# A change to a kernel

A Trainium2 kernel in Tile. Each change is traced through the code before it is run; then its result is given, and at the end why.

## The inputs

From the reference program:

~~~python
D_MODEL = 1024
BATCH = 1
SEQ = 256
DEPTH = 2
N_HEADS = 16
HEAD_DIM = D_MODEL // N_HEADS
D_FF = ((8 * D_MODEL // 3 + 127) // 128) * 128
CONV_WIDTH = 3
CHUNK = 64
Q_BLOCK = 128
N_A_LAYERS = DEPTH // 2
N_B_LAYERS = DEPTH - N_A_LAYERS
RMS_EPS = 1e-6
FORGET_BIAS = 3.0
N_MIXERS = 2
N_ATTN_LAYERS = (DEPTH + 1) // 2
N_REC_LAYERS = DEPTH // 2
HEAD_DIM_2 = 64
N_HEADS_2 = D_MODEL // HEAD_DIM_2
N_KV_HEADS = 2
GROUP = N_HEADS_2 // N_KV_HEADS
ATTN_WIDTH = N_HEADS_2 * HEAD_DIM_2
KV_WIDTH = N_KV_HEADS * HEAD_DIM_2
ATTN_IN = 2 * ATTN_WIDTH + 2 * KV_WIDTH
WINDOW = 128
ATTN_BLOCK = 128
ROPE_THETA = 500000.0
ROPE_DIM = HEAD_DIM_2 // 4
REC_HEADS = 8
REC_KEY_DIM = 128
REC_VALUE_DIM = D_MODEL // REC_HEADS
FORGET_DIM = REC_HEADS * REC_KEY_DIM
REC_WIDTH = REC_HEADS * REC_VALUE_DIM
REC_IN = 2 * FORGET_DIM + 2 * REC_WIDTH
REC_CHUNK = 32
NORM_EPS = 1e-6
_drawn_inputs = setup_inputs
def setup_inputs(seed=0):
    out = dict(first_inputs(seed))
    for name, value in second_inputs(seed + 1).items():
        if name != "x":
            out[name + "_2"] = value
    return out
def setup_inputs(seed=0):
    import zlib
    import numpy as np
    out = dict(_drawn_inputs(seed))
    spreads = {}
    factors = {'pre_norm_w_2': 3.141,
     'post_norm_w_2': 4.831,
     'attn_sinks_2': 5.254,
     'rec_lb_logits_2': 2.802,
     'rec_gnorm_w_2': 27.207,
     'attn_b_out_2': 8.0}
    for name, (base, spread) in spreads.items():
        noise = np.random.default_rng([zlib.crc32(name.encode()), seed]).standard_normal(out[name].shape)
        drawn = base * np.exp(spread * noise) if base else spread * noise
        out[name] = __import__('jax').numpy.asarray(drawn.astype(out[name].dtype))
    for name, factor in factors.items():
        out[name] = (out[name] * factor).astype(out[name].dtype)
    return out
~~~

## The kernel

This version passes the check below. Parts that the changes do not touch are left out, as marked.

~~~python
from contextlib import ExitStack
import numpy as np
import concourse.bass as bass
import concourse.tile as tile
from concourse import mybir
from concourse._compat import with_exitstack
F32 = mybir.dt.float32
F32R = mybir.dt.float32r
BF16 = mybir.dt.bfloat16
U8 = mybir.dt.uint8
I32 = mybir.dt.int32
AF = mybir.ActivationFunctionType
ALU = mybir.AluOpType
AX = mybir.AxisListType
P = 128
T = 256
D = 1024
KC = D // P
H = 16
DH = 64
DFF = 2816
NFF = DFF // P
EPS = 1e-6
NEG = -1.0e30
PCOLS = {}
_off = 0
for _n, _w in (
    ("sb_pre", 8), ("sb_post", 8), ("kv_g", 8), ("fox_pre", 8), ("fox_post", 8),
    ("ffn_pre0", 8), ("ffn_pre1", 8), ("ffn_post0", 8), ("ffn_post1", 8),
    ("pre2_0", 8), ("pre2_1", 8), ("post2_0", 8), ("post2_1", 8), ("b_out", 8),
    ("lg0", 8), ("lg1", 8), ("bq", 8), ("bz", 8), ("bk", 1), ("bv", 1),
    ("gn", 1), ("sinks", 16), ("b_f", 1),
    ("cw0", 4 * 2 * NFF), ("cw1", 4 * 2 * NFF),
):
    PCOLS[_n] = (_off, _w)
    _off += _w
NPAR = _off
LEVELS = (1, 2, 4, 8, 16, 32, 64)
@with_exitstack
def tile_model(
    ctx: ExitStack, tc, x_t, par, pos, cf, cb, cm,
    w_qkv, w_o, w_kv, w_f, w_fq, w_fo, w_up, w_dn, w_ain, w_aout, w_rin, w_rout,
    out, dbg=None,
):
    nc = tc.nc
    V, S, G, PE = nc.vector, nc.scalar, nc.gpsimd, nc.tensor
    const = ctx.enter_context(tc.tile_pool(name="const", bufs=1))
    wraw = ctx.enter_context(tc.tile_pool(name="wraw", bufs=3))
    wspl = ctx.enter_context(tc.tile_pool(name="wspl", bufs=7))
    big = ctx.enter_context(tc.tile_pool(name="big", bufs=2))
    tmp = ctx.enter_context(tc.tile_pool(name="tmp", bufs=2))
    psum = ctx.enter_context(tc.tile_pool(name="psum", bufs=8, space=bass.MemoryType.PSUM))
    def bank(shape=(P, 2, T)):
        return psum.tile(list(shape), F32, tag="b", name="bank")
    def act_set(dt, name):
        return big.tile([P, KC, T], dt, tag="set", name=name, bufs=6)
    def t2(name, shape=(P, 2, T), dt=F32):
        return tmp.tile(list(shape), dt, tag="t2", name=name, bufs=16)
    hx = big.tile([P, KC, T], F32, tag="h", name="hx", bufs=2)
    pt = const.tile([P, NPAR], F32, name="pt")
    cft = const.tile([P, 4 * P + 2], F32, name="cft")
    cbt = const.tile([P, 9 * P + H], BF16, name="cbt")
    cmt = const.tile([P, 8, P], U8, name="cmt")
    rc, rs, rcq, rsq = [const.tile([P, T], F32, name=n) for n in ("rc", "rs", "rcq", "rsq")]
    wfh = const.tile([P, KC, H], F32R, name="wfh")
    wfl = const.tile([P, KC, H], F32R, name="wfl")
    mhalf = const.tile([P, 1], F32, name="mhalf")
    warm = const.tile([P, T], BF16, name="warm")
    NP0 = 160
    def first_loads():
        nc.scalar.dma_start(pt[:, 0:NP0], par[:, 0:NP0])
        raws = feed.start()
        for q in range(4):
            nc.sync.dma_start(hx[:, 2 * q:2 * q + 2], x_t[:, 2 * q:2 * q + 2])
            for i in range(2):
                c = slice(q * 512, q * 512 + 512)
                (nc.scalar if q == 0 and i == 0 else nc.sync).dma_start(raws[i][:, c], srcs[i][:, c])
        V.memset(mhalf, -0.5)
        V.memset(warm, 1.0)
    def more_loads():
        nc.sync.dma_start(cft, cf)
        feed.load()
        nc.sync.dma_start(pt[:, NP0:], par[:, NP0:])
        stage = act_set(F32, "stage").rearrange("p c t -> p (c t)")
        nc.sync.dma_start(stage[:, 0:9 * P + H], cb)
# ... lines 86 to 90 left out
        def casts():
            V.tensor_copy(cbt, stage[:, 0:9 * P + H])
# ... lines 93 to 96 left out
    ident = cft[:, 0:P]
# ... lines 98 to 102 left out
    identb = cbt[:, 0:P]
    m_strict = cbt[:, P:2 * P]
    m_causal = cbt[:, 2 * P:3 * P]
    m_gqa = cbt[:, 3 * P:6 * P]
    m_fox = cbt[:, 6 * P:9 * P]
    sel = cbt[:, 9 * P:9 * P + H]
    def pc(name, i=0, n=1):
        o, w = PCOLS[name]
        return pt[:, o + i:o + i + n]
# ... lines 112 to 118 left out
    def ffn_srcs(layer):
        r, d = [], 0
        for j in range(NFF):
            r.append(w_up[layer, j])
            if j >= 5 and j % 2 == 1:
                r.append(w_dn[layer, d])
# ... lines 125 to 138 left out
    class Feed:
        def __init__(self):
# ... lines 141 to 146 left out
            self.done = set()
            self.late = None
        def load(self):
            while self.loaded < NG and self.loaded < self.split // 2 + NR and self.late is None:
# ... lines 151 to 162 left out
        def quarter(self, q):
            for i in range(2):
                p, c = 2 * i + q // 2, slice(q % 2 * 512, q % 2 * 512 + 512)
                raw = self.raw[i][:, q * 512:q * 512 + 512]
                S.copy(self.hi[p][:, c], raw)
                V.tensor_tensor(self.lo[p][:, c], raw, self.hi[p][:, c].bitcast(F32), op=ALU.subtract)
            self.split = q + 1
        def flush(self):
            if self.late is not None:
# ... lines 172 to 174 left out
        def pump(self, n=1):
            for _ in range(n):
# ... lines 177 to 179 left out
                if i >= NG or (p >= NH and (p - NH) not in self.done):
# ... lines 181 to 185 left out
                S.copy(self.hi[p], raw)
# ... lines 187 to 192 left out
        def need(self, p):
# ... lines 194 to 197 left out
            if self.late is not None and self.late[0] == p:
                self.flush()
    feed = Feed()
    class Gran:
# ... lines 202 to 213 left out
        def end(self, half):
            feed.done.add(2 * self.i + half)
    class Lazy:
        def __init__(self, f):
            self.f, self.v = f, None
        def __call__(self):
            if self.v is None:
                self.v = self.f()
            return self.v
    def mm3(o, wh, wl, ah, al, first, last, tok=False, part=None):
        ps = [(wh, ah), (wl, ah), (wh, al)]
        for i in {None: (0, 1, 2), 0: (0, 1), 1: (2,)}[part]:
            w, x_ = ps[i][::-1] if tok else ps[i]
            PE.matmul(o, w, x_, start=(first and i == 0), stop=(last and i == 2), skip_group_check=True)
    def cols_unit(gr, bk, a, j, k, tok, part=None):
        def f():
            wh, wl = gr.get(k)
            ah, al = a
            c = slice(j * P, (j + 1) * P)
# ... lines 233 to 240 left out
    def cols(a, tok=False, then=None):
        gr, bk = Gran(KC), Lazy(bank)
        us = [cols_unit(gr, bk, a, j, k, tok) for k in range(KC) for j in range(2)]
        if then is not None:
            us.append(lambda: then(bk()))
        return us
    def cols_outer(a, toks):
        gs = [(Gran(KC), Lazy(bank)) for _ in toks]
        per = [[cols_unit(gr, bk, a, j, k, tok, part) for part in range(2)
                for (gr, bk), tok in zip(gs, toks) for j in range(2)] for k in range(KC)]
        return per, [bk for _, bk in gs]
    def rows_unit(gr, acc, kk, c, act, first, last):
        def f():
            wh, wl = gr.get(kk)
            ah, al = act
            cs = slice(c * P, (c + 1) * P)
# ... lines 257 to 268 left out
    def spread(us, fs, step=2):
        step = min(step, len(us) // max(len(fs), 1))
        assert step > 0
        r = []
        for i, u in enumerate(us):
            r.append(u)
            if i % step == step - 1 and i // step < len(fs):
                r.append(fs[i // step])
        return r
    cnt = [0]
    def run(units, slots=(), pool=0):
        n, m, done = len(units), len(slots), 0
        for i, u in enumerate(units):
            while done < m and done * n <= i * m:
                for f in slots[done]:
                    f()
                done += 1
            u()
            cnt[0] += 1
            feed.pool = pool - i
            if cnt[0] % 4 == 0:
                feed.pump()
        feed.pool = 0
        for sl in slots[done:]:
            for f in sl:
                f()
    def pipeline(items, stride, offs, start=lambda i: 0):
        m = len(items) - 1
        slots = [[] for _ in range(start(m) + m * stride + offs[max(len(st) for st in items) - 1] + 1)]
        for i, st in enumerate(items):
            for s, f in enumerate(st):
                slots[start(i) + i * stride + offs[s]].append(f)
        return slots
    def place(slots, n, unit, stages, step=1):
        at = -(-(unit + 1) * len(slots) // n)
# ... lines 304 to 311 left out
    class SumSq:
        def __init__(self):
            self.run, self.tail, self.b = None, [], None
        def add(self, src, bias=0.0, tail=False):
# ... lines 316 to 343 left out
        G.tensor_tensor(r, r, mhalf.to_broadcast([P, n]), op=ALU.pow)
# ... lines 345 to 351 left out
    def enter(chunk, gains, toks, table=None, before=None):
        sets = [(act_set(F32R, "ah"), act_set(F32R, "al")) for _ in gains]
        per, bks = cols_outer(sets[0], toks)
# ... lines 355 to 385 left out
        sl = [[], [lambda: ssq.cols(True)], [inv], [], [rows_mm], [lambda: V.tensor_copy(rstd, box[0])]]
# ... lines 387 to 389 left out
    def leave(h, acc, last_units, g, bias=None, last=False):
# ... lines 391 to 410 left out
        if last:
            rs_ = tmp.tile([P, T], F32, tag="rstd", name="rb", bufs=2)
            S.copy(rs_, rb)
            for E, c, n in ((V, 0, 2), (G, 2, 1), (V, 3, 2), (G, 5, 1), (V, 6, 1), (V, 7, 1)):
                c = slice(c, c + n)
                t = t2("rt", (P, n, T))
                rr = (rs_ if E is G else rb).rearrange("p (o t) -> p o t", o=1).to_broadcast([P, n, T])
                E.tensor_tensor(t, hn[:, c], rr, op=ALU.mult)
                E.tensor_tensor(t, t, h[:, c], op=ALU.add)
                (nc.scalar if E is G else nc.sync).dma_start(out[:, c], t)
            return
        keep_warm(WARM[1])
        def chunk(c):
            t = tmp.tile([P, T], F32, tag="rt", name="rt", bufs=2)
            V.tensor_tensor(t, hn[:, c], rb, op=ALU.mult)
            V.tensor_tensor(hn[:, c], t, h[:, c], op=ALU.add)
            return hn[:, c]
        return hn, chunk
    def bc2(r):
        return r.rearrange("p (o t) -> p o t", o=1).to_broadcast([P, 2, T])
    def split2(src, hi, lo):
        S.copy(hi, src)
        V.tensor_tensor(lo, src, hi.bitcast(F32), op=ALU.subtract)
    def split_stages(src, hi, lo):
        return [lambda: S.copy(hi, src()),
                lambda: V.tensor_tensor(lo, src(), hi.bitcast(F32), op=ALU.subtract)]
    def acc_banks():
        return [bank() for _ in range(4)]
    dbgs = [0]
    def debug(h):
        if dbg is not None:
# ... lines 442 to 447 left out
    def rope_angles():
        ang, n = t2("ang", (P, T)), t2("rn", (P, T))
        def s0():
            V.tensor_copy(ang, rcq.bitcast(I32))
            V.tensor_scalar(ang, ang, invf, None, op0=ALU.mult)
            V.tensor_scalar(n, ang, float(1 / (2 * np.pi)), MAGIC, op0=ALU.mult, op1=ALU.add)
        def s1():
            V.tensor_scalar(n, n, MAGIC, None, op0=ALU.subtract)
            V.scalar_tensor_tensor(rs, n, -TWO_PI_1, ang, op0=ALU.mult, op1=ALU.add)
            V.scalar_tensor_tensor(rs, n, -TWO_PI_2, rs, op0=ALU.mult, op1=ALU.add)
        def s2():
            V.scalar_tensor_tensor(rs, n, -TWO_PI_3, rs, op0=ALU.mult, op1=ALU.add)
# ... lines 460 to 462 left out
        def s4():
            V.tensor_scalar(rc, rc, -1.0, float(np.pi / 2), op0=ALU.mult, op1=ALU.add)
# ... lines 465 to 470 left out
        V.tensor_scalar(rs, rs, rsgn, None, op0=ALU.mult)
        V.tensor_scalar(rcq, rc, 0.125, None, op0=ALU.mult)
        V.tensor_scalar(rsq, rs, 0.125, None, op0=ALU.mult)
# ... lines 474 to 476 left out
    def lower_bounds():
        w = tmp.tile([P, 8, KC], F32, tag="lb", name="lb", bufs=1)
        l0, l1 = pc("lg0", 0, 8), pc("lg1", 0, 8)
# ... lines 480 to 483 left out
        def s1():
            S.activation(w[:, 1:3], w[:, 1:3], AF.Exp)
        def s2():
            V.tensor_tensor(w[:, 3], w[:, 1], w[:, 2], op=ALU.add)
            V.reciprocal(w[:, 3], w[:, 3])
# ... lines 489 to 491 left out
        def s4():
            V.tensor_tensor(w[:, 4], w[:, 1], w[:, 2], op=ALU.add)
            V.tensor_tensor(w[:, 4], w[:, 4], w[:, 1], op=ALU.subtract)
        def s5():
            V.tensor_scalar(w[:, 5], w[:, 4], -1.0, 1.0, op0=ALU.mult, op1=ALU.add)
# ... lines 497 to 503 left out
        def s8():
            for src, dst in ((w[:, 4], lbA), (w[:, 5], lbC)):
                V.tensor_tensor(dst, dst, src, op=ALU.add)
# ... lines 507 to 509 left out
    def pv(heads):
        b = bank((P, T))
        for s in range(2):
            for i, (v, w) in enumerate(heads):
                PE.matmul(b[64 * i:64 * i + 64, s * P:T], v(s), w()[:, s * T:(s + 1) * T - s * P], start=(s == 0),
                          stop=(s == 1), skip_group_check=True)
        return b
    def stick(h, chunk):
        (a,), rstd, rcol, (bq, bk), sl = enter(chunk, ["sb_pre"], [False, False], LOGEXP, feed.quarter)
        oh, ol = act_set(F32R, "oh"), act_set(F32R, "ol")
        Q, K, W, OB, pair = {}, {}, {}, {}, {}
        def ev_q(g, b):
            Q[g] = t2("q")
            V.scalar_tensor_tensor(Q[g], b, 0.125, bc2(rstd), op0=ALU.mult, op1=ALU.mult)
        def ev_k(g, b):
            K[g] = t2("k")
            V.tensor_tensor(K[g], b, bc2(rstd), op=ALU.mult)
        def ev_v(g, b):
            W[g] = t2("v")
            for tt in range(2):
                S.activation(W[g][:, tt], b[:, tt], AF.Copy, scale=rcol()[:, tt:tt + 1])
        n = T + P
        def head(g, c, hh):
            o = 64 * hh
            st = {}
            def z_mm():
                ks, qs = K[g][o:o + 64, c], Q[g][o:o + 64, c]
                z = st["z"] = bank((P, 512))
                PE.matmul(z[:, 0:T], ks[:, 0:P], qs, start=True, stop=False, skip_group_check=True)
                PE.matmul(z[:, T:n], ks[:, P:T], qs[:, P:T], start=False, stop=False, skip_group_check=True)
                PE.matmul(z[:, 0:P], identb, m_strict, start=False, stop=False, skip_group_check=True)
                PE.matmul(z[:, T:n], identb, m_strict, start=False, stop=True, skip_group_check=True)
            def softplus():
                e = st["e"] = t2("e", (P, n))
                S.activation(e, st["z"][:, :n], AF.Abs)
                S.activation(e, e, AF.Exp, scale=-1.0)
                S.activation(e, e, AF.Ln, bias=1.0)
            def softplus2():
                sp = st["sp"] = t2("sp", (P, n))
                V.scalar_tensor_tensor(sp, st["z"][:, :n], 0.0, st["e"], op0=ALU.max, op1=ALU.add)
            def later_mm():
                z, sp = st["z"], st["sp"]
                PE.matmul(z[:, 0:T], negtri, sp[:, 0:T], start=False, stop=False, skip_group_check=True)
                PE.matmul(z[:, P:T], negone, sp[:, T:n], start=False, stop=False, skip_group_check=True)
                PE.matmul(z[:, T:n], negtri, sp[:, T:n], start=False, stop=True, skip_group_check=True)
            def weights():
                at = st["at"] = t2("at", (P, n))
                S.activation(at, st["z"][:, :n], AF.Exp)
            pair.setdefault((g, c), []).append((lambda s: W[g][:, s, c * P + o:c * P + o + 64], lambda: st["at"]))
            def pv_mm():
                OB[g, c] = pv(pair[g, c])
            r = [z_mm, softplus, softplus2, later_mm, weights]
            return r + ([pv_mm] + split_stages(lambda: OB[g, c], oh[:, 2 * g + c], ol[:, 2 * g + c]) if hh else [])
        run(cols(a, True, lambda b: ev_v(0, b)), sl + [[lambda: ev_q(0, bq)], [lambda: ev_k(0, bk)], [casts], []])
        acc = Lazy(acc_banks)
        kcs = [(oh[:, c], ol[:, c]) for c in range(KC)]
        us = []
        for g in range(1, 4):
            us += (cols(a, False, lambda b, g=g: ev_q(g, b)) + cols(a, False, lambda b, g=g: ev_k(g, b))
                   + cols(a, True, lambda b, g=g: ev_v(g, b)))
        for i in range(3):
            us += rows(acc, kcs[2 * i:2 * i + 2], i == 0)
        heads = [head(g, c, hh) for g in range(4) for c in range(2) for hh in range(2)]
        slots = pipeline(heads, 5, (0, 1, 3, 5, 6, 8, 9, 10))
        slots[20].append(later)
        for i, f in enumerate(lower_bounds() + rope_angles()):
            slots[28 + i].append(f)
        slots[-1].append(rope_sines)
        run(us, slots, len(us) - 16)
        return leave(h, acc, rows_last(acc, kcs[6:8]), "sb_post")
    def ffn(h, chunk, layer, side=()):
        (a,), rstd, _, bs, sl = enter(chunk, [f"ffn_pre{layer}"], [False, False], "gelu_apprx_tanh_and_others")
        cw = f"cw{layer}"
        acts = {}
        def conv(b, j):
            u, cv, ge, gu = t2("u"), t2("cv"), t2("ge", (P, T)), t2("gu", (P, T))
# ... lines 586 to 589 left out
            def tap(s, t):
                i = 4 * (2 * j + s)
                n = 2 - t
                V.scalar_tensor_tensor(cv[:, s, n:T], u[:, s, 0:T - n], pc(cw, i + t), cv[:, s, n:T],
                                       op0=ALU.mult, op1=ALU.add)
            def s0():
                V.tensor_tensor(u, b, bc2(rstd), op=ALU.mult)
            def s1():
                for s in range(2):
                    i = 4 * (2 * j + s)
                    S.activation(cv[:, s], u[:, s], AF.Identity, scale=pc(cw, i + 2), bias=pc(cw, i + 3))
# ... lines 601 to 606 left out
                tap(1, 0)
            def s4():
                V.tensor_tensor(gu, ge, cv[:, 1], op=ALU.mult)
            def s5():
                S.copy(hi, gu)
            def s6():
                V.tensor_tensor(lo, gu, hi.bitcast(F32), op=ALU.subtract)
            pend.extend([s0, s1, s2, s3, s4, s5, s6])
        pend = []
        def go(us):
            sl = [[f] for f in pend]
            pend.clear()
            run(us, sl, len(us) if j < NFF - 1 else 0)
        conv(bs[0], 0)
        conv(bs[1], 1)
        first = list(pend)
        pend[:] = [f for x in sl for f in x] + [f for x in zip(first[:7], first[7:]) for f in x]
        acc = Lazy(acc_banks)
        d = 0
        for j in range(2, NFF):
            if j == 12:
                pend.extend(side)
            go(cols(a, False, lambda b: conv(b, j)))
            if j % 2 == 1 and j >= 5:
                go(rows(acc, [acts[2 * d], acts[2 * d + 1]], d == 0))
                d += 1
        while d < NFF // 2 - 1:
# ... lines 634 to 679 stand in the diff
        Q, K, W, OB, pair = {}, {}, {}, {}, {}
        def ev_q(g, b):
            Q[g] = t2("q")
            V.scalar_tensor_tensor(Q[g], b, 0.125, bc2(rstd), op0=ALU.mult, op1=ALU.mult)
        def ev_k(g, b):
            K[g] = t2("k")
            V.tensor_tensor(K[g], b, bc2(rstd), op=ALU.mult)
        def ev_v(g, b):
            W[g] = t2("v")
            for tt in range(2):
                S.activation(W[g][:, tt], b[:, tt], AF.Copy, scale=rcol()[:, tt:tt + 1])
        bf = bank((P, T))
        for k in range(KC):
            mm3(bf[:H], wfh[:, k], wfl[:, k], akv[0][:, k], akv[1][:, k], k == 0, k == KC - 1)
        g3 = tmp.tile([P, T], BF16, tag="g3", name="g3", bufs=1)
        xf, ef, one = t2("xf", (P, T)), t2("ef", (P, T)), t2("one", (P, T))
        def gate0():
            V.tensor_tensor(xf[:H], bf[:H], rstd[:H], op=ALU.mult)
            V.tensor_scalar(xf[:H], xf[:H], pc("b_f")[:H], -1.0, op0=ALU.add, op1=ALU.mult)
            V.memset(one[:H], 1.0)
            V.memset(g3, 0.0)
        def gate1():
            S.activation(ef[:H], xf[:H], AF.Abs)
            S.activation(ef[:H], ef[:H], AF.Exp, scale=-1.0)
            S.activation(ef[:H], ef[:H], AF.Ln, bias=1.0)
        def gate2():
            V.scalar_tensor_tensor(ef[:H], xf[:H], 0.0, ef[:H], op0=ALU.max, op1=ALU.add)
            V.tensor_tensor_scan(xf[:H], one[:H], ef[:H], 0.0, op0=ALU.mult, op1=ALU.add)
        def gate3():
            V.tensor_copy(g3[0:H], xf[:H])
            V.tensor_copy(ef[:H], g3[0:H])
            V.tensor_tensor(xf[:H], xf[:H], ef[:H], op=ALU.subtract)
        def gate4():
            V.tensor_copy(g3[32:32 + H], xf[:H])
# ... lines 714 to 733 stand in the diff
            + split[:2] + [[gate3]] + split[2:4] + [[gate4]] + split[4:], 99)
        run(cols(aq, False, lambda b: ev_q(0, b)), (), 99)
        acc = Lazy(acc_banks)
        kcs = [(oh[:, c], ol[:, c]) for c in range(KC)]
        us = []
        for g in range(1, 4):
            q = cols(aq, False, lambda b, g=g: ev_q(g, b)) if g == 1 else []
            us += q or (cols(akv, False, lambda b, g=g: ev_k(g, b)) + cols(aq, False, lambda b, g=g: ev_q(g, b))
# ... lines 742 to 749 stand in the diff
        e = t2(name)
# ... lines 751 to 765 stand in the diff
            V.tensor_scalar(kv[:, 0], kv[:, 0], pc("bk"), None, op0=ALU.add)
            V.tensor_scalar(kv[:, 1], kv[:, 1], pc("bv"), None, op0=ALU.add)
        def rot_k():
            ksh = t2("ksh", (P, T))
            V.stream_shuffle(ksh, kv[:, 0], SHUF)
            V.tensor_tensor(ksh, ksh, rs, op=ALU.mult)
            V.tensor_tensor(kr, kv[:, 0], rc, op=ALU.mult)
            V.tensor_tensor(kr, kr, ksh, op=ALU.add)
        def tr_v():
            vb = bank((P, 2, P))
            for tt in range(2):
                PE.transpose(vb[:, tt], kv[:, 1, tt * P:(tt + 1) * P], ident)
            V.tensor_copy(vt, vb)
        def ev_z(g, b):
            u = t2("zu")
            f = silu_stages(zs[:, 2 * g:2 * g + 2], u, "ze", G)
            def bias():
                for c in range(2):
                    V.tensor_scalar(u[:, c], u[:, c], pc("bz", 2 * g + c), None, op0=ALU.add)
            silu[g] = [lambda: V.tensor_tensor(u, b, bc2(rstd), op=ALU.mult), bias] + f
        def ev_q(g, b):
            q, qs_ = t2("q"), t2("qsh")
            Q[g] = q
            def bias():
                for c in range(2):
                    V.tensor_scalar(q[:, c], q[:, c], pc("bq", 2 * g + c), None, op0=ALU.add)
            def rot():
                V.tensor_tensor(qs_, qs_, bc2(rsq), op=ALU.mult)
                V.tensor_tensor(q, q, bc2(rcq), op=ALU.mult)
# ... lines 795 to 814 stand in the diff
            return [lambda k=k: silu[g][k]() for k in range(8)]
        ev_q(0, bq)
        run(cols(a, False, lambda b: ev_z(0, b)), sl + [[lambda: ev_kv(bkv)], [rope[0][0]], [rope[0][1]], [rot_k]], 99)
        us, ends = [], []
        for g in range(1, 4):
            us += cols(a, False, lambda b, g=g: ev_q(g, b))
            ends.append((len(us) - 1, q_of(g)))
            us += cols(a, False, lambda b, g=g: ev_z(g, b))
            ends.append((len(us) - 1, z_of(g)))
        acc = Lazy(acc_banks)
# ... lines 825 to 832 stand in the diff
            place(slots, len(us), unit, stages)
        run(us, slots, len(us) - 16)
        return leave(h, acc, rows_last(acc, kcs[6:8]), "post2_0", bias="b_out")
    REC = (6, (1, 5, 10, 13), (3, 6, 9, 13, 16, 18, 20, 22, 24), (24, 82, 138, 192))
    def hgrn(h, chunk):
        sts = []
        for i in range(2):
            st = tmp.tile([P, 2, 3, P], F32, tag=f"st{i}", name=f"st{i}", bufs=1)
            G.memset(st, 0.0)
            sts.append(st)
        (a,), rstd, rcol, (bf, bq), sl = enter(chunk, ["pre2_1"], [False, False])
        oh, ol = act_set(F32R, "oh"), act_set(F32R, "ol")
        F, U, W, ZU, ready = {}, {}, {}, {}, set()
        def ev(d, g, b):
            if g not in d:
                d[g] = t2("ev")
            V.tensor_tensor(d[g], b, bc2(rstd), op=ALU.mult)
        def ev_v(g, b):
            W[g] = t2("v")
            for tt in range(2):
                S.activation(W[g][:, tt], b[:, tt], AF.Copy, scale=rcol()[:, tt:tt + 1])
            ready.add(("v", g))
        states = [act_set(F32, "state") for _ in range(2)]
        def rec(g):
            st = sts[g % 2]
            X = {}
            kk, pp, rr, q = [states[g % 2][:, 2 * i:2 * i + 2] for i in range(4)]
            def gates():
                l, ls = t2("l"), t2("ls")
# ... lines 862 to 864 left out
                def g2():
                    G.memset(rr, 0.0)
                    for c in range(2):
                        i = 2 * g + c
                        S.activation(l[:, c], ls[:, c], AF.Abs, scale=-1.0, bias=lbD[:, i:i + 1])
                        V.tensor_scalar(pp[:, c], ls[:, c], lbC[:, i:i + 1], lbA[:, i:i + 1], op0=ALU.add, op1=ALU.max)
                def g3():
                    for c in range(2):
                        i = 2 * g + c
                        S.activation(kk[:, c], F[g][:, c], AF.Exp, bias=lbC[:, i:i + 1])
                return [lambda: S.activation(l, F[g], AF.Abs), lambda: S.activation(l, l, AF.Exp, scale=-1.0),
                        lambda: S.activation(l, l, AF.Ln, bias=1.0), g1, g2,
                        lambda: S.activation(l, l, AF.Exp, scale=-1.0), lambda: S.activation(l, l, AF.Ln, bias=1.0),
                        g3, lambda: G.tensor_tensor(pp, pp, l, op=ALU.add), lambda: ready.add(("k", g))]
            def query():
                return silu_stages(q, U[g], "qe", G) + [lambda: ready.add(("q", g))]
            def scores(lhs, rhs):
                b = bank((P, 2, 2, P))
                for c in range(2):
                    for tt in range(2):
                        s_ = slice(tt * P, (tt + 1) * P)
                        PE.matmul(b[:, c, tt], lhs[:, c, s_], rhs[:, c, s_], start=(c == 0 and tt == 0), stop=True, skip_group_check=True)
                return b
            def select(b, mask):
                mk = cmt[:, mask].rearrange("p (o t) -> p o t", o=1).to_broadcast([P, 2, P])
                for c in range(2):
                    V.copy_predicated(st[:, c, 0:3:2], mk, b[:, c])
            def diag_mm():
                assert ("k", g) in ready and ("q", g) in ready
                X["b", -1] = scores(kk, q)
# ... lines 895 to 900 left out
            def lev_exp(li):
                def f():
                    m, halves = views(li)
                    ex = X["ex", li] = t2("ex")
                    (p0, p1), (r0, r1), (e0, e1) = halves(pp), halves(rr), halves(ex)
                    S.activation(e1, p1, AF.Exp)
                    if m > 1:
                        S.activation(e0, r0, AF.Exp)
                    if m < P:
                        nb = T // m
                        G.tensor_tensor(r0, r0, p1[:, :, m - 1:m].to_broadcast([P, nb, m]), op=ALU.add)
                        G.tensor_tensor(p1, p1, p0[:, :, m - 1:m].to_broadcast([P, nb, m]), op=ALU.add)
                return f
            def lev_mul(li):
                def f():
                    m, halves = views(li)
                    qk = X["qk", li] = t2("qk")
                    (e0, e1), (y0, y1) = halves(X["ex", li]), halves(qk)
# ... lines 919 to 925 left out
            def lev_mm(li):
                def f():
                    qk = X["qk", li]
                    if li < len(LEVELS):
                        X["b", li] = scores(qk, qk)
                    else:
                        b = X["b", li] = bank((P, 2, P))
                        for c in range(2):
                            PE.matmul(b[:, c], qk[:, c, 0:P], qk[:, c, P:T], start=(c == 0), stop=True, skip_group_check=True)
                return f
            def lev_sel(li):
                def f():
                    if li < len(LEVELS):
                        select(X["b", li], li if li >= 0 else 7)
                    else:
                        S.copy(st[:, :, 1], X["b", li])
                return f
            def out_mm():
                ob = X["ob"] = bank()
                v = W[g]
                assert ("v", g) in ready
                for c in range(2):
                    vs = slice(c * P, (c + 1) * P)
                    PE.matmul(ob[:, c], v[:, 0, vs], st[:, c, 0:2].rearrange("p a t -> p (a t)"), start=(c == 0), stop=False, skip_group_check=True)
                    PE.matmul(ob[:, c, P:T], v[:, 1, vs], st[:, c, 2], start=False, stop=True, skip_group_check=True)
            def out_sq():
                X["sq"] = t2("osq")
                S.activation(X["sq"], X["ob"], AF.Square)
            def out_rms():
                sq = X["sq"]
                b = bank((P, 4, 2))
                for i in range(4):
                    PE.matmul(b[:, i], sq[:, i // 2, (i % 2) * P:(i % 2 + 1) * P], ones_d[:, 0:2], start=(i == 0), stop=True, skip_group_check=True)
                X["rc"] = rms_of(b, 4, float(D // P))
            def out_row():
                X["rb"] = rms_rows(X["rc"])
            def out_row2():
                X["rn"] = t2("orn")
                S.copy(X["rn"].rearrange("p c t -> p (c t)"), X["rb"])
            def out_norm():
                y = X["y"] = t2("y")
                V.scalar_tensor_tensor(y, X["ob"], pc("gn"), X["rn"], op0=ALU.mult, op1=ALU.mult)
            def out_gate():
                assert ("z", g) in ready
                G.tensor_tensor(X["y"], X["y"], ZU[g], op=ALU.mult)
            c = slice(2 * g, 2 * g + 2)
            body = {0: [diag_mm], 3: [lev_sel(-1)]}
            def at(k, f):
                body.setdefault(k, []).append(f)
# ... lines 975 to 979 left out
            for k, f in zip(REC[2], [out_mm, out_sq, out_rms, out_row, out_row2, out_norm, out_gate]
                            + split_stages(lambda: X["y"], oh[:, c], ol[:, c])):
# ... lines 982 to 984 left out
        kcs = [(oh[:, c], ol[:, c]) for c in range(KC)]
        def ev_z(g, b):
            u, ZU[g] = t2("zu"), t2("zs")
            return [lambda: V.tensor_tensor(u, b, bc2(rstd), op=ALU.mult)] + silu_stages(ZU[g], u, "ze", G) + [
                lambda: ready.add(("z", g))]
        recs = [rec(g) for g in range(4)]
        F[0], U[0] = t2("ev"), t2("ev")
        run(cols(a, True, lambda b: ev_v(0, b)), sl + [[lambda: ev(F, 0, bf)], [lambda: ev(U, 0, bq)], []], 99)
        us, late = [], [(0, recs[0][0], 2), (1, recs[0][1], 2)]
        for nm in RIN[3:]:
            k, g = nm[0], int(nm[1])
            if k == "F":
                us += cols(a, False, lambda b, g=g: ev(F, g, b))
                late.append((len(us), recs[g][0], 3))
            elif k == "U":
                us += cols(a, False, lambda b, g=g: ev(U, g, b))
                late.append((len(us), recs[g][1], 3))
            elif k == "V":
                us += cols(a, True, lambda b, g=g: ev_v(g, b))
            else:
                us += cols(a, False, lambda b, g=g: ZU.__setitem__(("u", g), b))
                late.append((len(us), lambda g=g: ev_z(g, ZU["u", g]), 2))
        for i in range(3):
            us += rows(acc, kcs[2 * i:2 * i + 2], i == 0)
        n = len(us)
        slots = [[] for _ in range(n)]
        for g in range(4):
            for k, fs in recs[g][2].items():
                slots[min(REC[3][g] + k, n - 1)] += fs
        def start(at, f, step):
            def go():
                for i, x in enumerate(f()):
                    slots[at + i * step].append(x)
            slots[at].insert(0, go)
        for at, f, step in late:
            start(at, f, step)
        run(us, slots, 16)
# ... lines 1022 to 1033 left out
def _cols(w, order):
    k = w.shape[0] // P
    w = np.concatenate([w[:, s:s + n] for s, n in order], axis=1)
# ... lines 1037 to 1041 left out
def _consts():
# ... lines 1043 to 1052 left out
    cb = np.zeros((P, 9 * P + H), np.float32)
# ... lines 1054 to 1056 left out
    after = np.where(i[None, :] > i[:, None], 0.0, NEG)
    cb[:, 3 * P:6 * P] = np.concatenate([causal, after, causal], 1)
    cb[:, 6 * P:9 * P] = np.concatenate([causal, 0 * causal, causal], 1)
    for h in range(H):
# ... lines 1061 to 1068 left out
def _arrays(x, sb_pre_g, sb_w_qkv, sb_w_o, sb_post_g, kv_norm_g, w_kvf, b_f, fox_pre_g, fox_w_q,
# ... lines 1070 to 1084 left out
    pair = lambda a: a.reshape(2, 8, DH).transpose(1, 0, 2).reshape(-1)
# ... lines 1086 to 1099 left out
    heads = [(b + DH * (8 * s + j), DH) for b in (0, 1280) for j in range(8) for s in range(2)]
# ... lines 1101 to 1119 left out
def kernel(**inputs):
# ... lines 1121 to 1125 left out
    for name, a in host.items():
        arrays[f"in_{name}_dram"] = a
        args.append(nc.dram_tensor(f"in_{name}_dram", a.shape, mybir.dt.from_np(a.dtype), kind="ExternalInput").ap())
    for i, (shape, dtype) in enumerate(_OUTS):
        dt = mybir.dt.from_np(np.dtype(dtype))
        args.append(nc.dram_tensor(f"out_{i}_dram", shape, dt, kind="ExternalOutput").ap())
# ... lines 1132 to 1136 left out
~~~

## The check

Each version is built for the chip and then run in the instruction-level simulator with its race detector on. The run must end, and the outputs must be finite and agree with the reference within bounds. A version can fail by a data race, a semaphore race, a deadlock, NaN or inf, wrong values, a read of memory that it has not written, or a refusal by the build. The simulator fills memory that was never written with NaN and refuses most reads of bytes that still belong to an earlier tile. Tile gives a tile its slot at its first write; tiles of one tag take their slots in the order in which the code first writes them, while other ready work may be reordered; a deadlock over slots is found when the kernel is built.

## Change 1, to the kernel above

~~~diff
--- before.py
+++ after.py
@@ -634,46 +634,52 @@
             go(rows(acc, [acts[2 * d], acts[2 * d + 1]]))
             d += 1
         return leave(h, acc, rows_last(acc, [acts[2 * d], acts[2 * d + 1]]), f"ffn_post{layer}")
-    def soft_pv(zf, sink, vs_of, pair, key, OB, fin):
-        n = T + P
+    def soft_pair(zm, zf, sinks, vs_of, done):
         st = {}
-        def z_mm():
-            st["z"] = bank((P, 512))
-            zf(st["z"])
+        w = [tmp.tile([P, 2, 2], F32, tag=f"nm{i}", name="nm", bufs=3) for i in range(5)]
+        def bc(x):
+            return x.rearrange("p (o h) -> p o h", o=1).to_broadcast([P, 2, 2])
+        def z_mm(i):
+            if i == 0:
+                st["z"] = bank(), bank()
+                zm(st["z"][0][:, 0].rearrange("p (h t) -> p h t", h=2), st["z"][1])
+            z0, z1 = st["z"]
+            zf(i, z0[:, 0].rearrange("p (h t) -> p h t", h=2)[:, i], z1[:, i])
         def row_max():
-            z = st["z"]
-            w = st["w"] = tmp.tile([P, 8], F32, tag="nm", name="nm", bufs=6)
-            V.reduce_max(w[:, 0:1], z[:, 0:P], axis=AX.X, negate=(sink is None))
-            V.reduce_max(w[:, 1:2], z[:, P:n], axis=AX.X, negate=(sink is None))
-            if sink is not None:
-                V.tensor_scalar(w[:, 0:2], w[:, 0:2], sink, -1.0, op0=ALU.max, op1=ALU.mult)
-        def exps():
-            z, w = st["z"], st["w"]
-            p = st["p"] = t2("p", (P, n))
-            if sink is not None:
-                S.activation(w[:, 4:6], w[:, 0:2], AF.Exp, bias=sink)
-            S.activation(p[:, 0:P], z[:, 0:P], AF.Exp, bias=w[:, 0:1], accum_out=w[:, 2:3])
-            S.activation(p[:, P:n], z[:, P:n], AF.Exp, bias=w[:, 1:2], accum_out=w[:, 3:4])
+            z0, z1 = st["z"]
+            neg = sinks is None
+            V.reduce_max(w[0][:, 0], z0[:, 0].rearrange("p (h t) -> p h t", h=2), axis=AX.X, negate=neg)
+            V.reduce_max(w[0][:, 1], z1, axis=AX.X, negate=neg)
+            if not neg:
+                V.scalar_tensor_tensor(w[0], w[0], -1.0, bc(sinks[2]), op0=ALU.mult, op1=ALU.min)
+        def exps(i):
+            z0, z1 = st["z"]
+            p = st["p", i] = t2("p", (P, T + P))
+            if sinks is not None:
+                S.activation(w[2][:, :, i], w[0][:, :, i], AF.Exp, bias=sinks[i])
+            S.activation(p[:, 0:P], z0[:, 0, i * P:(i + 1) * P], AF.Exp, bias=w[0][:, 0, i:i + 1], accum_out=w[1][:, 0, i:i + 1])
+            S.activation(p[:, P:], z1[:, i], AF.Exp, bias=w[0][:, 1, i:i + 1], accum_out=w[1][:, 1, i:i + 1])
         def norm():
-            p, w = st["p"], st["w"]
-            if sink is not None:
-                V.tensor_tensor(w[:, 2:4], w[:, 2:4], w[:, 4:6], op=ALU.add)
-            V.reciprocal(w[:, 6:8], w[:, 2:4])
-            V.tensor_scalar(p[:, 0:P], p[:, 0:P], w[:, 6:7], None, op0=ALU.mult)
-            V.tensor_scalar(p[:, P:n], p[:, P:n], w[:, 7:8], None, op0=ALU.mult)
-        def tr():
-            p = st["p"]
-            tb = st["tb"] = bank((P, 512))
-            PE.transpose(tb[:, 0:P], p[:, 0:P], ident)
-            PE.transpose(tb[:, P:T], p[:, P:T], ident)
-            PE.transpose(tb[:, T:n], p[:, T:n], ident)
-        def tr2():
-            st["pT"] = t2("pT", (P, n))
-            S.copy(st["pT"], st["tb"][:, :n])
-        pair.setdefault(key, []).append((vs_of, lambda: st["pT"]))
+            if sinks is not None:
+                V.tensor_tensor(w[1], w[1], w[2], op=ALU.add)
+            V.reciprocal(w[3], w[1])
+            for i in range(2):
+                p = st["p", i]
+                V.tensor_scalar(p[:, 0:P], p[:, 0:P], w[3][:, 0, i:i + 1], None, op0=ALU.mult)
+                V.tensor_scalar(p[:, P:], p[:, P:], w[3][:, 1, i:i + 1], None, op0=ALU.mult)
+        def tr(i):
+            p = st["p", i]
+            tb = st["tb", i] = bank((P, 3, P))
+            for j in range(3):
+                PE.transpose(tb[:, j], p[:, j * P:(j + 1) * P], ident)
+        def tr2(i):
+            st["pT", i] = t2("pT", (P, T + P))
+            S.copy(st["pT", i].rearrange("p (j t) -> p j t", j=3), st["tb", i])
         def pv_mm():
-            OB[key] = pv(pair[key])
-        return [z_mm, row_max, exps, norm, tr, tr2] + ([pv_mm] + fin if fin else [])
+            done(pv([(lambda s, i=i: vs_of(i, s), lambda i=i: st["pT", i]) for i in range(2)]))
+        return [lambda: z_mm(0), lambda: z_mm(1), row_max, lambda: exps(0), lambda: exps(1), norm,
+                lambda: tr(0), lambda: tr2(0), lambda: tr(1), lambda: tr2(1), pv_mm]
+    FOX = (10, (0, 1, 2, 4, 5, 7, 9, 10, 11, 12, 14, 15, 16))
     def fox(h, chunk):
         (akv, aq), rstd, rcol, (bk, bv), sl = enter(chunk, ["kv_g", "fox_pre"], [False, True], LOGEXP)
         oh, ol = act_set(F32R, "oh"), act_set(F32R, "ol")
@@ -714,20 +720,24 @@
             V.tensor_copy(ef[:H], g3[32:32 + H])
             V.tensor_tensor(xf[:H], xf[:H], ef[:H], op=ALU.subtract)
             V.tensor_copy(g3[64:64 + H], xf[:H])
-        n = T + P
-        def head(g, c, hh):
-            o = 64 * hh
-            hd = 4 * g + 2 * c + hh
-            def zf(z):
+        def heads(g, c):
+            def zm(z0, z1):
+                m0 = m_fox[:, 0:P].rearrange("p (o t) -> p o t", o=1).to_broadcast([P, 2, P])
+                m1 = m_fox[:, P:].rearrange("p (o t) -> p o t", o=1).to_broadcast([P, 2, T])
+                PE.matmul(z0, identb, m0, start=True, stop=False, skip_group_check=True)
+                PE.matmul(z1, identb, m1, start=True, stop=False, skip_group_check=True)
+            def zf(i, z0, z1):
+                o, hd = 64 * i, 4 * g + 2 * c + i
                 ks, qs = K[g][o:o + 64, c], Q[g][o:o + 64, c]
                 sl = sel[0:96, hd:hd + 1].to_broadcast([96, P])
-                PE.matmul(z[:, 0:n], identb, m_fox, start=True, stop=False, skip_group_check=True)
-                PE.matmul(z[:, 0:P], sl, g3[0:96, 0:P], start=False, stop=False, skip_group_check=True)
-                PE.matmul(z[:, P:n], sl, g3[0:96, :], start=False, stop=False, skip_group_check=True)
-                PE.matmul(z[:, 0:P], qs[:, 0:P], ks[:, 0:P], start=False, stop=False, skip_group_check=True)
-                PE.matmul(z[:, P:n], qs[:, P:T], ks, start=False, stop=True, skip_group_check=True)
-            fin = split_stages(lambda: OB[g, c], oh[:, 2 * g + c], ol[:, 2 * g + c]) if hh else []
-            return soft_pv(zf, None, lambda s: W[g][:, s, c * P + o:c * P + o + 64], pair, (g, c), OB, fin)
+                PE.matmul(z0, sl, g3[0:96, 0:P], start=False, stop=False, skip_group_check=True)
+                PE.matmul(z1, sl, g3[0:96, :], start=False, stop=False, skip_group_check=True)
+                PE.matmul(z0, qs[:, 0:P], ks[:, 0:P], start=False, stop=True, skip_group_check=True)
+                PE.matmul(z1, qs[:, P:T], ks, start=False, stop=True, skip_group_check=True)
+            def vs_of(i, s_):
+                return W[g][:, s_, c * P + 64 * i:c * P + 64 * i + 64]
+            return soft_pair(zm, zf, None, vs_of, lambda b: OB.__setitem__((g, c), b)) + split_stages(
+                lambda: OB[g, c], oh[:, 2 * g + c], ol[:, 2 * g + c])
         norm, split = sl[:6], sl[6:]
         run(cols(akv, False, lambda b: ev_k(1, b)) + cols(akv, True, lambda b: ev_v(1, b)),
             norm + [[gate0], [lambda: ev_k(0, bk)], [gate1], [lambda: ev_v(0, bv)], [gate2]]
@@ -742,8 +752,7 @@
                         + cols(akv, True, lambda b, g=g: ev_v(g, b)))
         for i in range(3):
             us += rows(acc, kcs[2 * i:2 * i + 2], i == 0)
-        heads = [head(g, c, hh) for g in range(4) for c in range(2) for hh in range(2)]
-        run(us, pipeline(heads, 5, (0, 1, 2, 3, 5, 6, 8, 9, 10)), len(us) - 16)
+        run(us, pipeline([heads(g, c) for g in range(4) for c in range(2)], *FOX), len(us) - 16)
         return leave(h, acc, rows_last(acc, kcs[6:8]), "fox_post")
     SHUF = [((i + 8) % 16 if i < 16 else i) for i in range(32)]
     def silu_stages(dst, u, name, last=V):
@@ -751,15 +760,17 @@
         return [lambda: S.activation(e, u, AF.Abs), lambda: S.activation(e, e, AF.Exp, scale=-1.0),
                 lambda: S.activation(e, e, AF.Ln, bias=1.0), lambda: V.scalar_tensor_tensor(e, u, 0.0, e, op0=ALU.min, op1=ALU.subtract),
                 lambda: S.activation(e, e, AF.Exp), lambda: last.tensor_tensor(dst, u, e, op=ALU.mult)]
-    GQ = (5, (0, 2, 4, 6, 9, 10, 12, 13, 14, 15), 8)
+    GQ = (9, (0, 1, 2, 4, 5, 7, 9, 10, 11, 12, 14, 15, 16, 17), 8)
     def gqa(h, chunk):
         (a,), rstd, _, (bkv, bq), sl = enter(chunk, ["pre2_0"], [False, False], LOGEXP)
         zs = act_set(F32, "zs")
         oh, ol = act_set(F32R, "oh"), act_set(F32R, "ol")
         kv = tmp.tile([P, 2, T], F32, tag="st0", name="kv", bufs=1)
         krv = tmp.tile([P, 2, T], F32, tag="st1", name="krv", bufs=1)
+        nsink = tmp.tile([P, H], F32, tag="nsink", name="nsink", bufs=1)
+        V.tensor_scalar(nsink.rearrange("p (j i) -> p i j", i=2), pc("sinks", 0, H).rearrange("p (i j) -> p i j", i=2), -1.0, None, op0=ALU.mult)
         kr, vt = krv[:, 0], krv[:, 1].rearrange("p (a b) -> p a b", a=2)
-        Q, OB, rope, silu, ready, pair = {}, {}, {}, {}, set(), {}
+        Q, OB, rope, silu, ready = {}, {}, {}, {}, set()
         n = T + P
         def ev_kv(b):
             V.tensor_tensor(kv, b, bc2(rstd), op=ALU.mult)
@@ -795,20 +806,25 @@
             rope[g] = [lambda: V.tensor_tensor(q, b, bc2(rstd), op=ALU.mult), bias,
                        lambda: V.stream_shuffle(qs_, q, SHUF), rot,
                        lambda: V.tensor_tensor(q, q, qs_, op=ALU.add), lambda: ready.add(g)]
-        def head(g, c, kvh):
-            o, j = 64 * kvh, 2 * g + c
-            def zf(z):
+        def heads(g, c):
+            j = 2 * g + c
+            y = {}
+            def zm(z0, z1):
+                m0 = m_gqa[:, 0:P].rearrange("p (o t) -> p o t", o=1).to_broadcast([P, 2, P])
+                m1 = m_gqa[:, P:].rearrange("p (o t) -> p o t", o=1).to_broadcast([P, 2, T])
+                PE.matmul(z0, identb, m0, start=True, stop=False, skip_group_check=True)
+                PE.matmul(z1, identb, m1, start=True, stop=False, skip_group_check=True)
+            def zf(i, z0, z1):
                 assert g in ready
-                q = Q[g]
-                PE.matmul(z[:, 0:n], identb, m_gqa, start=True, stop=False, skip_group_check=True)
-                PE.matmul(z[:, 0:P], q[o:o + 64, c, 0:P], kr[o:o + 64, 0:P], start=False, stop=False, skip_group_check=True)
-                PE.matmul(z[:, P:n], q[o:o + 64, c, P:T], kr[o:o + 64, :], start=False, stop=True, skip_group_check=True)
-            y = {}
+                q, o = Q[g], 64 * i
+                PE.matmul(z0, q[o:o + 64, c, 0:P], kr[o:o + 64, 0:P], start=False, stop=True, skip_group_check=True)
+                PE.matmul(z1, q[o:o + 64, c, P:T], kr[o:o + 64, :], start=False, stop=True, skip_group_check=True)
             def gated():
                 y[0] = t2("y", (P, T))
                 V.tensor_tensor(y[0], OB[j], zs[:, j], op=ALU.mult)
-            fin = [gated] + split_stages(lambda: y[0], oh[:, j], ol[:, j]) if kvh else []
-            return soft_pv(zf, pc("sinks", 8 * kvh + j), lambda s: vt[:, s, o:o + 64], pair, j, OB, fin)
+            sinks = [pc("sinks", 8 * i + j) for i in range(2)] + [nsink[:, 2 * j:2 * j + 2]]
+            return soft_pair(zm, zf, sinks, lambda i, s_: vt[:, s_, 64 * i:64 * i + 64], lambda b: OB.__setitem__(j, b)) + [
+                gated] + split_stages(lambda: y[0], oh[:, j], ol[:, j])
         def q_of(g):
             return [lambda k=k: rope[g][k]() for k in range(6)]
         def z_of(g):
@@ -825,8 +841,7 @@
         kcs = [(oh[:, c], ol[:, c]) for c in range(KC)]
         for i in range(3):
             us += rows(acc, kcs[2 * i:2 * i + 2], i == 0)
-        heads = [head(g, c, kvh) for g in range(4) for c in range(2) for kvh in range(2)]
-        slots = pipeline(heads, GQ[0], GQ[1], lambda i: GQ[2])
+        slots = pipeline([heads(g, c) for g in range(4) for c in range(2)], GQ[0], GQ[1], lambda i: GQ[2])
         place(slots, len(us), 0, [tr_v] + q_of(0)[2:])
         place(slots, len(us), 1, z_of(0))
         for unit, stages in ends:
~~~

### Trace

1. Hunks in order.
 - `soft_pv` becomes `soft_pair`: two heads share z banks `st["z"] = bank(), bank()`. Statistics move to five `[P, 2, 2]` tiles with tags `nm0`..`nm4`, bufs=3, and each head gets its own `p`, `tb` and `pT`. There are 11 stages, and `FOX` holds stride and offsets.
 - fox `head` becomes `heads(g, c)` with `zm` (mask) and `zf` (scores); the local `n` goes.
 - The fox pipeline now has 8 items.
 - gqa: new `GQ`, new `nsink` tile `[P, 16]`, `pair` removed.
 - gqa `head` becomes `heads`.
 - The gqa pipeline now has 8 items.

2. Shapes of the z banks. `bank()` is `[P, 2, 256]` fp32, 2048 bytes, exactly one bank. z0 uses `[:, 0]`, 256 columns seen as (h=2, t=128); z1 uses all 512 columns. `m0` is `m_fox[:, 0:P]` broadcast to `[P,2,128]`, and `m1` is `m_fox[:, P:]`, 256 columns, broadcast to `[P,2,256]`. The matmuls are 256 and 512 columns wide, within the 512-column limit. The broadcast is a zero step inside the partition, with dim 0 untouched.

3. Could a `start=True` wipe the other head's sums? Only `zm` has `start=True`, one matmul per bank, run in `if i == 0` before any `zf`. It covers all columns used and sets their bits, so each later `start=False` adds. By the Trainium skill's PSUM page, a first matmul clears the bank's bits; no second one arrives here. The early `stop=True` of head 0 changes nothing, as that page says the last flag has no effect. Head 1 still accumulates onto the mask.

4. Row tiles. In gqa, head 0 multiplies on partitions 0-63 and head 1 on 64-127, now into the same banks z0 and z1; before, each head had its own bank. The skill's PSUM page says that two TensorE writes from different row tiles into one bank collide if simultaneous. Can they be?
 - The order is z0 (rows 0-63), z1 (rows 0-63), then in the next slot z0 (rows 64-127), z1 (rows 64-127).
 - Slots and units: us has 96 cols units plus the rows units (body partly left out; 48 if 16 per call), so about 144 against 89 slots. `done * n <= i * m` puts at least one full-array unit between the slots of `z_mm(0)` and `z_mm(1)` as written.
 - In fox the K=96 `sl` matmuls also stand between them.
 - In gqa the same-bank pairs are separated by a matmul to the other bank even if the scheduler moves the unit: z0 by head 0's z1, z1 by head 1's z0.
 This is a real exposure if the scheduler brings them together, but the columns are disjoint and one queue issues them in order. It stays as a residual risk.

5. Softmax arithmetic, fox. `reduce_max` of z0 `[P,2,128]` over X gives `[P,2]` into `w[0][:, 0]`; z1 gives `w[0][:, 1]`, both negated. `exps(i)` uses biases `w[0][:, 0, i]` and `w[0][:, 1, i]` and writes sums to `w[1]` at the same indices. After i=0 and 1 all four entries are written, and then `V.reciprocal(w[3], w[1])` reads them. `w[2]` is read only under `sinks is not None`. No unwritten read follows.

6. Softmax arithmetic, gqa. `V.scalar_tensor_tensor(w[0], w[0], -1.0, bc(sinks[2]), op0=mult, op1=min)` gives min(-max, -sink) = -max(max, sink), as before. `bc` repeats over the block axis and keeps the head axis last, matching `w`. `nsink` column 2j+i takes -sinks[8i+j], and `nsink[:, 2*j:2*j+2]` reads heads i=0,1 of j, which agrees with `pc("sinks", 8 * i + j)`. `w[2][:, :, i]` covers both blocks, so two trips write all four before the add.

7. Is `pt` loaded where `nsink` reads? The sinks lie at columns 147-162, across NP0=160. The two loads `pt[:, 0:NP0]` and `pt[:, NP0:]` cover them, and Tile orders the reader after both. The sum closes there.

8. Transposes and pv. `tb` `[P,3,128]` is 1536 bytes, one bank. pT columns are: block 0 with keys 0, block 1 with keys 0, block 1 with keys 1. `pv` slices 0:256 for s=0 and 256:384 for s=1, written to `s * P:T`. This agrees. The lambdas bind `i=i`, and `done` stores OB under `(g, c)` or `j`, which the next stage reads.

9. Stage counts. Fox has 11+2 = 13 stages and 13 offsets; gqa has 11+3 = 14 and 14 offsets. Slots: fox 70+16+1 = 87, gqa 8+63+17+1 = 89.

10. Are Q, K, W, zs there in time?
 - fox: group g starts at slot 20g, as before (5 × 4g). pv at 20g+14 is later than the old 20g+13. The slot total of 87 against 86 moves each slot earlier by about 1%: with 160 units, slot 60 falls at unit 111 while q of g=3 ends at 96.
 - gqa: groups start at 8+18g. With 144 units q(1) lands in slots 10-15 (needed at 26), q(2) in 30-35 (needed at 44), q(3) in 50-55 (needed at 62). For z(3), slots 60-67 precede `gated` at 77. Group 0's `ready.add` is around slot 5, before slot 8. Most of `place` is left out, so its step is taken from its signature.

11. Are oh/ol written before `rows` reads them? In fox, chunk c is done at 10c+16: chunk 5 at 66, while the third rows group begins near slot 78. In gqa chunk 5 is done at 8+45+17 = 70 against slot 79. Chunks 6 and 7 end within the slots, before `rows_last`.

12. PSUM slots, tag `b`, 8 in all. Fox head 0 holds z from 0 to 5, tb0 9-10, tb1 11-12, the pv bank 14-16; the next head's z is held 10-15. At slot 12 that is z 2 + tb 1; at 14, z 2 + pv 1. With 4 accumulators that is 7, and 8 with a last cols bank. In gqa z is held 9-14 and tb0 9-10, giving the same peak. Older items are appended first in a slot, so reads that free a bank precede the next first write. No cycle is found.

13. SBUF slots. t2 has 16. Of new tiles at most three live together (pT0, pT1 and the next p), like before; in fox about six of Q, K, W accompany them. `nm` tiles are created for all 8 items up front, but get a slot at first write; consecutive items overlap by at most two, with bufs=3. `nm4`, and in fox `nm2`, are never written, so they take no slot by that rule. Growth is a few hundred bytes.

14. Names and legality. `n` is gone from fox, and no printed line there reads it. `pair` is gone from gqa, and no printed line reads it. PSUM is read only by V and S, one PSUM input per instruction, and the new V operands all start at partition 0.

15. Weighing: no fault is established. The riskiest new access is the two row tiles writing one z bank in gqa, held apart by `z_mm(0)` and `z_mm(1)` lying in different slots and by the alternation of z0 and z1. Smaller doubts are the unwritten `nm4` tile and PSUM pressure at the start of rows. The forecast is a pass.

Verdict before the run: it passes the check (chance of passing: 77 in 100).

### Result

The version failed with a data race.

~~~text
PsumBankConflict: PSUM bank conflict (core 0): PE WRITE(bank_4558) and the earlier PE WRITE(bank_4558) both use PSUM bank 3, partitions 0-31, and nothing orders them: the earlier instruction is PE instruction #2937 and engine PE is only synchronized with PE instructions through #2928. PSUM collision: two Tensor Engine matmuls from different row tiles (stationary operands at SBUF partitions 0 and 64, tiling mode 64x128) write the same PSUM bank quadrant (partitions 0-127 and 0-127) without ordering. The PE array runs different row tiles of one tiling mode concurrently; on trn2 this is NRT error 1004 (PSUM_COLLISION) at 4 or more fp32 columns per matmul and silently wrong sums at 1-2 columns.
Prior Instruction I-4564 :  PE Matmult wait:S[DVE_49]>=397 out=[dt.float32@bank_4558_set:[[512, 128], [1, 128]]] in=[dt.float32@k_4328_set:[[512, 64], [1, 128]], dt.float32@q_4516_set:[[512, 64], [1, 128]]] start_tensor_calc=False stop_tensor_calc=True tile_size=(64, 128) tile_position=(0, 0) 
Current Instruction I-4575 :  PE Matmult out=[dt.float32@bank_4558_set+128:[[512, 128], [1, 128]]] in=[dt.float32@k_4328_set+32768:[[512, 64], [1, 128]], dt.float32@q_4516_set+32768:[[512, 64], [1, 128]]] start_tensor_calc=False stop_tensor_calc=True tile_size=(64, 128) tile_position=(64, 0)  update:S[PE_49]+=15
~~~

## Trying a fix

Step 4 found it. In bank_4558, fox's shared z0, I-4564 writes columns 0-127 from row tile (0, 0) and I-4575 columns 128-255 from (64, 0); PE is synchronized only through #2928, before #2937. Each head needs its own bank, in fox and gqa.

~~~diff
--- before.py
+++ after.py
@@ -641,23 +641,22 @@
             return x.rearrange("p (o h) -> p o h", o=1).to_broadcast([P, 2, 2])
         def z_mm(i):
-            if i == 0:
-                st["z"] = bank(), bank()
-                zm(st["z"][0][:, 0].rearrange("p (h t) -> p h t", h=2), st["z"][1])
-            z0, z1 = st["z"]
-            zf(i, z0[:, 0].rearrange("p (h t) -> p h t", h=2)[:, i], z1[:, i])
+            z = st["z", i] = bank((P, 512))
+            zm(z[:, 0:T + P])
+            zf(i, z[:, 0:P], z[:, P:T + P])
         def row_max():
-            z0, z1 = st["z"]
             neg = sinks is None
-            V.reduce_max(w[0][:, 0], z0[:, 0].rearrange("p (h t) -> p h t", h=2), axis=AX.X, negate=neg)
-            V.reduce_max(w[0][:, 1], z1, axis=AX.X, negate=neg)
+            for i in range(2):
+                z = st["z", i]
+                V.reduce_max(w[0][:, 0, i:i + 1], z[:, 0:P], axis=AX.X, negate=neg)
+                V.reduce_max(w[0][:, 1, i:i + 1], z[:, P:T + P], axis=AX.X, negate=neg)
             if not neg:
                 V.scalar_tensor_tensor(w[0], w[0], -1.0, bc(sinks[2]), op0=ALU.mult, op1=ALU.min)
         def exps(i):
-            z0, z1 = st["z"]
+            z = st["z", i]
             p = st["p", i] = t2("p", (P, T + P))
             if sinks is not None:
                 S.activation(w[2][:, :, i], w[0][:, :, i], AF.Exp, bias=sinks[i])
-            S.activation(p[:, 0:P], z0[:, 0, i * P:(i + 1) * P], AF.Exp, bias=w[0][:, 0, i:i + 1], accum_out=w[1][:, 0, i:i + 1])
-            S.activation(p[:, P:], z1[:, i], AF.Exp, bias=w[0][:, 1, i:i + 1], accum_out=w[1][:, 1, i:i + 1])
+            S.activation(p[:, 0:P], z[:, 0:P], AF.Exp, bias=w[0][:, 0, i:i + 1], accum_out=w[1][:, 0, i:i + 1])
+            S.activation(p[:, P:], z[:, P:T + P], AF.Exp, bias=w[0][:, 1, i:i + 1], accum_out=w[1][:, 1, i:i + 1])
         def norm():
             if sinks is not None:
@@ -722,9 +721,6 @@
             V.tensor_copy(g3[64:64 + H], xf[:H])
         def heads(g, c):
-            def zm(z0, z1):
-                m0 = m_fox[:, 0:P].rearrange("p (o t) -> p o t", o=1).to_broadcast([P, 2, P])
-                m1 = m_fox[:, P:].rearrange("p (o t) -> p o t", o=1).to_broadcast([P, 2, T])
-                PE.matmul(z0, identb, m0, start=True, stop=False, skip_group_check=True)
-                PE.matmul(z1, identb, m1, start=True, stop=False, skip_group_check=True)
+            def zm(z):
+                PE.matmul(z, identb, m_fox, start=True, stop=False, skip_group_check=True)
             def zf(i, z0, z1):
                 o, hd = 64 * i, 4 * g + 2 * c + i
@@ -810,9 +806,6 @@
             j = 2 * g + c
             y = {}
-            def zm(z0, z1):
-                m0 = m_gqa[:, 0:P].rearrange("p (o t) -> p o t", o=1).to_broadcast([P, 2, P])
-                m1 = m_gqa[:, P:].rearrange("p (o t) -> p o t", o=1).to_broadcast([P, 2, T])
-                PE.matmul(z0, identb, m0, start=True, stop=False, skip_group_check=True)
-                PE.matmul(z1, identb, m1, start=True, stop=False, skip_group_check=True)
+            def zm(z):
+                PE.matmul(z, identb, m_gqa, start=True, stop=False, skip_group_check=True)
             def zf(i, z0, z1):
                 assert g in ready
~~~

Each z bank now receives the full mask matmul and the scores of one row tile only, as before the change, so no pair from partitions 0 and 64 meets in a bank. A pair of heads still takes two banks, the second one slot later, and the shared statistics stay. The four maxima fill `w[0]` entry by entry. The risk left is a fault in gqa, or in the left-out placing code, that this message hid. A pass is likely. Chance of passing: 87 in 100.

The patched version passed the check.

The pass confirms that a bank per head removes the conflict in fox, and that gqa, whose bank sharing no run reported by itself, passes with it; the patched version was not run on a chip. The patch cures the fault. It gives up the shared reductions: four `reduce_max` instead of two. "no pair from partitions 0 and 64 meets" is too wide: head 1's bank still takes the mask from partition 0, in another tiling mode.

## Why change 1 failed

The Trainium skill's PSUM page decides the case: different row tiles may not access one bank at the same time, and software must synchronize them. Between two TensorE writes to one bank of one tile, as here, Tile adds queue order only. Before the change, each head had its own `bank((P, 512))`.

Chip harm is real if the two tiles overlap. Here other matmuls stand between them as written; whether those prevent an overlap is unclear.

The trace in hindsight. Step 4 went wrong. It cited the row-tile rule and named the shared banks, then closed on "the columns are disjoint and one queue issues them in order". Disjoint columns are no defence: the Trainium skill's PSUM page reports the collision per bank and quadrant, and in these z matmuls the output spans all 128 partitions. Queue order is no defence either: the Trainium skill's TensorE page has matmuls start and end in program order while row tiles start about 4 ns apart, hence run concurrently.

Step 4 also took the intervening units, the K=96 `sl` matmuls and the z0/z1 alternation as separation, though none of them is a wait. The shared bank needed a wait or an explicit drain between the two row tiles, and `z_mm(0)` and `z_mm(1)` show none; the patched version removes the sharing instead.

Step 15 put the risk in gqa, while the reported operands point to fox; gqa had the same pattern, and no run reported it. The column, slot and offset counts of steps 7 and 9 hold. Steps 4 and 10 miss the unit that each `cols` call appends for `then`: before the rows units gqa has 102 units, not 96, and fox 119, not 112, which moves the slots of step 10 by about one and changes none of its conclusions.

To carry over. When a change makes two matmuls write one PSUM bank, compare the start partitions of their stationary operands: if they are different row tiles of one tiling mode and their outputs share a 32-partition quadrant, program order and disjoint columns do not suffice; a wait that covers the earlier matmul or an explicit drain between them, or a bank each, keeps them apart.
